# A change to a kernel

A Trainium2 kernel in Tile. Each change is traced through the code before it is run; then its result is given, and at the end why.

## The inputs

From the reference program:

~~~python
D_MODEL = 1024
BATCH = 1
SEQ = 512
DEPTH = 2
RET_HEADS = 4
RET_DK = 128
RET_DV = 128
FOX_HEADS = 8
FOX_DH = 64
D_FF = 2816
CHUNK = 128
Q_BLOCK = 128
ROPE_BASE = 10000.0
EPS = 1e-6
RET_QK = RET_HEADS * RET_DK
RET_V = RET_HEADS * RET_DV
FOX_W = FOX_HEADS * FOX_DH
IN_SPLITS = (RET_QK, RET_QK, RET_V, RET_V, FOX_W, FOX_W, FOX_W, FOX_HEADS, D_MODEL, D_MODEL)
IN_COLS = sum(IN_SPLITS)
kernel_name = "hybrid_retention_forgetting_attention_macaron"
_drawn_inputs = setup_inputs
def setup_inputs(seed: int = 0) -> dict:
    key = jax.random.key(seed)
    ks = jax.random.split(key, 16)
    f32 = jnp.float32
    def nrm(k, shape, fan_in):
        return jax.random.normal(k, shape, f32) * (fan_in ** -0.5)
    def gain(k, shape):
        return 1.0 + 0.02 * jax.random.normal(k, shape, f32)
    return {
        "x": jax.random.normal(ks[0], (BATCH, SEQ, D_MODEL), f32),
        "norm_ffn1": gain(ks[1], (DEPTH, D_MODEL)),
        "w_ffn1_in": nrm(ks[2], (DEPTH, D_MODEL, 2 * D_FF), D_MODEL),
        "w_ffn1_out": nrm(ks[3], (DEPTH, D_FF, D_MODEL), D_FF),
        "norm_mix": gain(ks[4], (DEPTH, D_MODEL)),
        "w_in": nrm(ks[5], (DEPTH, D_MODEL, IN_COLS), D_MODEL),
        "b_forget": jax.random.uniform(ks[6], (DEPTH, FOX_HEADS), f32, minval=1.0, maxval=4.0),
        "ret_norm": gain(ks[7], (DEPTH, RET_V)),
        "w_o_ret": nrm(ks[8], (DEPTH, RET_V, D_MODEL), RET_V),
        "w_o_fox": nrm(ks[9], (DEPTH, FOX_W, D_MODEL), FOX_W),
        "w_out": nrm(ks[10], (DEPTH, D_MODEL, D_MODEL), D_MODEL),
        "norm_ffn2": gain(ks[11], (DEPTH, D_MODEL)),
        "w_ffn2_in": nrm(ks[12], (DEPTH, D_MODEL, 2 * D_FF), D_MODEL),
        "w_ffn2_out": nrm(ks[13], (DEPTH, D_FF, D_MODEL), D_FF),
        "norm_final": gain(ks[14], (D_MODEL,)),
    }
def setup_inputs(seed=0):
    import zlib
    import numpy as np
    out = dict(_drawn_inputs(seed))
    spreads = {}
    factors = {'norm_ffn1': 3.833,
     'norm_mix': 2.747,
     'ret_norm': 6.456,
     'norm_ffn2': 5.226,
     'norm_final': 2.872}
    for name, (base, spread) in spreads.items():
        noise = np.random.default_rng([zlib.crc32(name.encode()), seed]).standard_normal(out[name].shape)
        drawn = base * np.exp(spread * noise) if base else spread * noise
        out[name] = __import__('jax').numpy.asarray(drawn.astype(out[name].dtype))
    for name, factor in factors.items():
        out[name] = (out[name] * factor).astype(out[name].dtype)
    return out
~~~

## The kernel

This version passes the check below. Lines that stand in the diff are not repeated here, as marked.

~~~python
from contextlib import ExitStack
import concourse.bass as bass
from concourse import mybir
from concourse._compat import with_exitstack
F32 = mybir.dt.float32
FR = mybir.dt.float32r
AF = mybir.ActivationFunctionType
ALU = mybir.AluOpType
AX = mybir.AxisListType
PSUM = bass.MemoryType.PSUM
DRAM = bass.MemoryType.DRAM
P = 128
T = 512
D = 1024
KD = D // P
TB = T // P
DEPTH = 2
DFF = 2816
NFF = DFF // P
FF_PARTS = ((0, 12), (12, 10))
RH = 4
FH = 8
FD = 64
EPS = 1e-6
NEG = -1e30
# ... lines 26 to 33 stand in the diff
    tc,
    x,
    norm_ffn1,
    w_ffn1_in,
    w_ffn1_out,
    norm_mix,
    w_in,
    b_forget,
    ret_norm,
    w_o_ret,
    w_o_fox,
    w_out,
    norm_ffn2,
    w_ffn2_in,
    w_ffn2_out,
    norm_final,
    c_cos,
# ... lines 51 to 57 stand in the diff
    nc = tc.nc
# ... lines 59 to 78 stand in the diff
    load(ident, c_ident)
    NV = 6 * KD + DEPTH * 4
    gvec = const.tile([P, P], F32, name="gvec")
    G.memset(gvec, 0.0)
    load(gvec[0:DEPTH * KD], norm_ffn1.rearrange("l (m p) -> (l m) p", p=P))
    gcol = const.tile([P, P], F32, name="gcol")
    ones = const.tile([P, P], F32, name="ones")
# ... lines 86 to 92 stand in the diff
        c = (n * DEPTH + l) * KD + m
        return gcol[:, c:c + 1]
    def rgain(l, h):
# ... lines 96 to 102 stand in the diff
        for n, v in ((1, norm_mix), (2, norm_ffn2)):
            load(
                gvec[n * DEPTH * KD:(n + 1) * DEPTH * KD, :],
                v.rearrange("l (m p) -> (l m) p", p=P),
# ... lines 107 to 118 stand in the diff
        S.copy(hi, src)
        (lo_eng or V).tensor_tensor(out=lo, in0=src, in1=hi.bitcast(F32), op=ALU.subtract)
    def rows(w, r0, r1, c0, c1):
        return w[r0:r1, c0:c1].rearrange("(k p) c -> p k c", p=P)
    def halves(nm, dims, idx):
        n = dims[0] * dims[1]
        res = []
        for i, a in enumerate(idx):
            h = wp.tile([P, 1024], FR, tag="wH", bufs=WB, name=f"wH_{nm}{i}")
            lo = wp.tile([P, 1024], FR, tag="wL", bufs=WB, name=f"wL_{nm}{i}")
            h3, l3 = (
                x[:, 0:n].rearrange("p (k c) -> p k c", k=dims[0]) for x in (h, lo)
            )
            split(a, h3, l3)
            res.append((h3, l3))
        return res
    def staged(nm, parts, nk, nc_):
        w = wp.tile([P, 2048], F32, tag="wst", bufs=2, name=f"wst_{nm}")
        w = w[:, 0:nk * nc_].rearrange("p (k c) -> p k c", k=nk)
        for ks, cs, src in parts:
            load(w[:, ks, cs], src)
        return w
    ALL = slice(None)
    def pair(nm, parts, nk=KD):
        w = staged(nm, parts, nk, 2 * P)
        return halves(nm, (nk, P), [w[:, :, j * P:(j + 1) * P] for j in range(2)])
    def cols2(w, c, r0=0, r1=D):
        return [(ALL, ALL, rows(w, r0, r1, c, c + 2 * P))]
    def mm3(o, wh, wl, mh, ml, first, last):
        PE.matmul(o, wh, mh, start=first, stop=False)
        PE.matmul(o, wh, ml, start=False, stop=False)
        PE.matmul(o, wl, mh, start=False, stop=last)
    def proj(o, w, mvH, mvL, k0=0, nk=KD, first=True, last=True):
        h, lo = w
        for k in range(nk):
            mm3(
                o, h[:, k0 + k], lo[:, k0 + k], mvH[k], mvL[k],
                first and k == 0, last and k == nk - 1,
            )
    def proj_tok(o, b, w, k0, nk, last_k, mvH, mvL):
        h, lo = w
        bs = slice(b * P, (b + 1) * P)
        for k in range(nk):
            kk = k0 + k
            PE.matmul(o, mvH[kk][:, bs], h[:, k], start=kk == 0, stop=False)
            PE.matmul(o, mvH[kk][:, bs], lo[:, k], start=False, stop=False)
            PE.matmul(o, mvL[kk][:, bs], h[:, k], start=False, stop=kk == last_k)
# ... lines 166 to 197 stand in the diff
    def rpow(sums, count, nm):
        n = sums.shape[1]
        ms, r = small([P, n], f"ms{nm}"), small([P, n], f"rs{nm}")
        V.tensor_scalar(
            out=ms, in0=sums, scalar1=1.0 / count, scalar2=EPS, op0=ALU.mult, op1=ALU.add
        )
        G.tensor_tensor(out=r, in0=ms, in1=mhalf[:, 0:n], op=ALU.pow)
# ... lines 205 to 211 stand in the diff
            c = (f0 + j) * P
            if j == 0 and first:
                cha, chb = first
            else:
                cha = pair(f"{nm}a{f0 + j}", cols2(w, c))
                chb = None
            sil = []
# ... lines 219 to 239 stand in the diff
        return uH, uL
    def lazy_stats():
        got = []
        def R():
            if not got:
                got.append(stats()[1])
            return got[0]
        return R
    def ffn(l, which, w_i, w_o, nxt, first=None):
        R = lazy_stats()
        for pi, (f0, nf) in enumerate(FF_PARTS):
            uH, uL = ffn_in(R, w_i[l], f0, nf, f"f{which}{l}", first if pi == 0 else None)
            if first and pi == 0:
# ... lines 253 to 259 stand in the diff
                        f"o{which}{l}_{f0}_{m0}_{q}",
                        cols2(w_o[l], m0 * P, r0, r0 + half * P), half,
                    )
                    for jj in range(2):
                        u0 = q * half
                        proj(
                            os_[jj], ch[jj], uH[u0:u0 + half], uL[u0:u0 + half],
                            nk=half, first=q == 0, last=q == 1,
                        )
                for jj in range(2):
                    m = m0 + jj
                    V.scalar_tensor_tensor(
                        out=xs[m], in0=os_[jj], scalar=0.5, in1=xs[m],
                        op0=ALU.mult, op1=ALU.add,
                    )
                    if pi == 1:
                        prep(nxt[0], nxt[1], m)
    def ffn_last(l, w_i, w_o):
        R = lazy_stats()
        xt = []
# ... lines 280 to 294 stand in the diff
                        )
                    S.copy(xt[b][n], o)
        def add(b, n, o, c0=0, c1=T):
            xv = xt[b][n][:, c0:c1]
            V.scalar_tensor_tensor(
                out=xv, in0=o, scalar=0.5, in1=xv, op0=ALU.mult, op1=ALU.add
            )
            return xv
        f0, nf = FF_PARTS[0]
# ... lines 304 to 310 stand in the diff
                w = staged(nm, [(ALL, ALL, rows(w_o[l], r0, r0 + 4 * P, n * T, (n + 1) * T))], 4, T)
                for i, wh in enumerate(halves(nm, (2, T), [w[:, 0:2], w[:, 2:4]])):
                    for b in range(TB):
                        proj_tok(os_[b], b, wh, k0 + 2 * i, 2, nf - 1, uH, uL)
            for b in range(TB):
                add(b, n, os_[b])
        f0, nf = FF_PARTS[1]
        uH, uL = ffn_in(R, w_i[l], f0, nf, f"f2{l}")
        wl = [[], []]
        for n in range(2):
            for k0 in range(0, nf, 4):
                nk = min(4, nf - k0)
                r0 = (f0 + k0) * P
                w = staged(
                    f"oz_{n}_{k0}",
# ... lines 326 to 342 stand in the diff
        def finish(b, cols):
            s1 = small([P, 1], "s1")
            V.tensor_reduce(out=s1, in_=ss[b][:, 0:cols], op=ALU.add, axis=AX.X)
            r1 = rpow(s1, D, "f")
            for n in range(2):
                if n == 0:
                    S.activation(xt[b][n], xt[b][n], AF.Copy, scale=r1)
                else:
                    V.tensor_scalar(
                        out=xt[b][n], in0=xt[b][n], scalar1=r1, scalar2=None, op0=ALU.mult
                    )
                load(out[0, b * P:(b + 1) * P, n * T:(n + 1) * T], xt[b][n])
        for b in range(TB - 1):
            out_block(b, 0)
        for b in range(TB - 1):
            out_block(b, 1, col=1)
            finish(b, 2)
        b = TB - 1
        out_block(b, 0)
        out_block(b, 1, 0, T // 2, col=1)
        out_block(b, 1, T // 2, T, col=2)
        finish(b, 3)
# ... lines 365 to 449 stand in the diff
                got.extend(pair(
                    f"fqk{l}{p}",
                    [(ALL, slice(0, P), rows(w, 0, D, C_FQ + p * P, C_FQ + (p + 1) * P)),
                     (ALL, slice(P, 2 * P), rows(w, 0, D, C_FK + p * P, C_FK + (p + 1) * P))],
# ... lines 454 to 537 stand in the diff
                if jj == 0:
                    c0 = (C_GR, C_GF)[gi]
# ... lines 540 to 546 stand in the diff
        rqks = {}
        sgs = {}
        yH, yL = [None] * RH, [None] * RH
        def rqk(h):
            got = []
# ... lines 552 to 558 stand in the diff
                CR, SR = rot
                if n == 0:
                    got.extend(pair(
                        f"rqk{l}{h}",
                        [(ALL, slice(0, P), rows(w, 0, D, C_RQ + h * P, C_RQ + (h + 1) * P)),
                         (ALL, slice(P, 2 * P), rows(w, 0, D, C_RK + h * P, C_RK + (h + 1) * P))],
# ... lines 565 to 576 stand in the diff
        def rgate(h0):
            got = []
            def one(jj):
                if jj == 0:
# ... lines 581 to 626 stand in the diff
            done = 0
            for i, f in enumerate(main):
                f()
                upto = (i + 1) * len(fill) // len(main)
# ... lines 631 to 650 stand in the diff
                 (slice(4, 8), ALL, rows(w_o_fox[l], 0, 4 * P, m * P, (m + 2) * P))],
# ... lines 652 to 700 stand in the diff
        V.tensor_copy(xs[m], o)
    class Pieces:
        def __init__(self, got, i):
            self.got, self.i = got, i
        def __getitem__(self, at):
            return self.got[at[1]][self.i]
    first = [[(Pieces(g, 0), Pieces(g, 1)) for g in gg] for gg in first]
    for l in range(DEPTH):
        ffn(l, 1, w_ffn1_in, w_ffn1_out, (1, l), first if l == 0 else None)
        mix(l)
        if l + 1 < DEPTH:
            ffn(l, 2, w_ffn2_in, w_ffn2_out, (0, l + 1))
        else:
            ffn_last(l, w_ffn2_in, w_ffn2_out)
def _tables():
    import numpy as np
    f = np.float32
    half = P // 2
    inv = np.power(f(10000.0), -np.arange(0, P, 2, dtype=f) / f(P)).astype(f)
    ang = (np.arange(T, dtype=f)[:, None] * inv[None, :]).astype(f)
    cos, sin = np.cos(ang).astype(f).T, np.sin(ang).astype(f).T
    c_cos = np.concatenate([cos, cos], 0)
    c_sin = np.concatenate([sin, -sin], 0)
    lg = np.log1p(-np.exp2(-5.0 - np.arange(RH)))
    diff = np.arange(T)[None, :] - np.arange(P)[:, None]
    dec = np.where(diff >= 0, np.exp(lg[:, None, None] * np.maximum(diff, 0)), 0.0) * P ** -0.5
    i = np.arange(P)
    return {
        "c_cos": np.ascontiguousarray(c_cos, dtype=f),
# ... lines 730 to 749 stand in the diff
        a = np.ascontiguousarray(inputs[name] if name in inputs else tables[name])
        arrays[f"in_{name}"] = a
        args.append(
            nc.dram_tensor(f"in_{name}", a.shape, mybir.dt.from_np(a.dtype), kind="ExternalInput").ap()
        )
    o = nc.dram_tensor("out_0", (1, T, D), F32, kind="ExternalOutput").ap()
    with tile.TileContext(nc) as tc:
        trunk(tc, *args, o)
    r = run_bass_kernel_spmd(nc, [arrays], core_ids=[0])
    return r.results[0]["out_0"]
~~~

## The check

Each version is built for the chip and then run in the instruction-level simulator with its race detector on. The run must end, and the outputs must be finite and agree with the reference within bounds. A version can fail by a data race, a semaphore race, a deadlock, NaN or inf, wrong values, a read of memory that it has not written, or a refusal by the build. The simulator fills memory that was never written with NaN and refuses most reads of bytes that still belong to an earlier tile. Tile gives a tile its slot at its first write; tiles of one tag take their slots in the order in which the code first writes them, while other ready work may be reordered; a deadlock over slots is found when the kernel is built. The race detector takes semaphore waits and drains, with what follows from them, as order. Queue order serves between TensorE's matmuls and transposes, except in the row-tile case below; on another engine it does not order a compute instruction's write after an earlier compute instruction's read, whatever the distance. It also counts as data races, when nothing orders them, two engines on one PSUM bank and 32-partition quadrant, reads included; two matmuls from different row tiles of one tiling mode into one bank and quadrant; and two Pool instructions in which different Q7 cores both read or both write the same 16 partitions, the cores being counted from each operand's start partition. A wait on an engine's compute instruction covers its earlier compute instructions. Most reads of SBUF or PSUM bytes last written under another tensor's name are refused, padding included.

## Change 1, to the kernel above

~~~diff
--- before.py
+++ after.py
@@ -26,8 +26,8 @@
 C_RQ, C_RK, C_RV, C_RG = 0, 512, 1024, 1536
 C_FQ, C_FK, C_FV, C_FF = 2048, 2560, 3072, 3584
 C_GR, C_GF = 3592, 4616
-NS = 78
-WB = 3
+SLOTS = {"x": 8, "xh": 16, "v": 8, "o": 8, "g": 8, "r": 3, "qk": 8, "a": 8, "t": 5}
+WB = 4
 @with_exitstack
 def trunk(
     ctx: ExitStack,
@@ -51,7 +51,6 @@
     c_sin,
     c_decay,
     c_mask,
-    c_tri,
     c_ident,
     out,
 ):
@@ -59,20 +58,23 @@
     V, S, G, PE = nc.vector, nc.scalar, nc.gpsimd, nc.tensor
     const = ctx.enter_context(tc.tile_pool(name="const", bufs=1))
     wp = ctx.enter_context(tc.tile_pool(name="wp", bufs=1))
-    sp = ctx.enter_context(tc.tile_pool(name="sp", bufs=NS))
+    sp = ctx.enter_context(tc.tile_pool(name="sp", bufs=1))
     tp = ctx.enter_context(tc.tile_pool(name="tp", bufs=2))
     dp = ctx.enter_context(tc.tile_pool(name="dp", bufs=2, space=DRAM))
     ps = ctx.enter_context(tc.tile_pool(name="ps", bufs=1, space=PSUM))
-    def st(name, dt=F32):
-        return sp.tile([P, T], dt, tag="s", name=name)
-    def blocks(name, dt=F32):
-        return st(name, dt).rearrange("p (b t) -> p b t", b=TB)
+    def st(tag, name, dt=F32):
+        return sp.tile([P, T], dt, tag=tag, bufs=SLOTS[tag], name=name)
+    def wide(name, dt=F32):
+        return sp.tile([P, 10 * P], dt, tag="wide", bufs=4, name=name)
+    def wide_pair(name):
+        t = wide(name, FR)
+        return t[:, 0:T], t[:, T:2 * T]
     def small(shape, name, dt=F32, bufs=2):
         return tp.tile(shape, dt, tag=name, bufs=bufs, name=name)
     def pst(tag, bufs, name):
         return ps.tile([P, T], F32, tag=tag, bufs=bufs, name=name)
-    def acc(name):
-        return pst("acc", 4, name)
+    def acc(name, other=False):
+        return pst("lg", 2, name) if other else pst("acc", 3, name)
     def load(dst, src):
         nc.sync.dma_start(dst, src)
     ident = const.tile([P, P], F32, name="ident")
@@ -86,7 +88,6 @@
     G.memset(ones, 1.0)
     mhalf = const.tile([P, TB], F32, name="mhalf")
     G.memset(mhalf, -0.5)
-    tri = const.tile([P, P], F32, name="tri")
     identR = const.tile([P, P], FR, name="identR")
     maskR = const.tile([P, P], FR, name="maskR")
     def gain(n, l, m):
@@ -96,7 +97,7 @@
         c = 6 * KD + l * 4 + h
         return gcol[:, c:c + 1]
     def gains(a, b):
-        o = pst("pt", 1, "gT")
+        o = pst("pt", 2, "gT")
         PE.transpose(o[:, 0:P], gvec, ident)
         V.tensor_copy(gcol[:, a:b], o[:, a:b])
     def rest_of_constants():
@@ -107,12 +108,11 @@
             )
         load(gvec[6 * KD:NV, :], ret_norm.rearrange("l (m p) -> (l m) p", p=P))
         gains(DEPTH * KD, NV)
-        load(tri, c_tri)
-        m32 = st("m32")
+        m32 = st("t", "m32")
         load(m32[:, 0:P], c_mask)
         S.copy(maskR, m32[:, 0:P])
         S.copy(identR, ident)
-    xs = [st(f"x{m}") for m in range(KD)]
+    xs = [st("x", f"x{m}") for m in range(KD)]
     xH, xL = [None] * KD, [None] * KD
     sqa = [None]
     def split(src, hi, lo, lo_eng=None):
@@ -166,32 +166,34 @@
     def prep(n, l, m, src=None):
         g = gain(n, l, m)
         src = xs[m] if src is None else src
-        xH[m], xL[m] = st(f"xH{m}", FR), st(f"xL{m}", FR)
+        xH[m], xL[m] = st("xh", f"xH{m}", FR), st("xh", f"xL{m}", FR)
         S.activation(xH[m], src, AF.Copy, scale=g)
         V.scalar_tensor_tensor(
             out=xL[m], in0=src, scalar=g, in1=xH[m].bitcast(F32),
             op0=ALU.mult, op1=ALU.subtract,
         )
-        sq = st(f"sq{m}")
+        sq = st("a", f"sq{m}")
         S.activation(sq, src, AF.Square)
         if m == 0:
             sqa[0] = sq
         else:
             G.tensor_tensor(out=sqa[0], in0=sqa[0], in1=sq, op=ALU.add)
     def to_dram(cols, n, nm):
-        o = pst("pt", 1, f"{nm}T")
+        o = pst("pt", 2, f"{nm}T")
         PE.transpose(o[0:n, 0:P], cols, ident)
         sb = small([P, P], "rowsT")
         V.tensor_copy(sb[0:n], o[0:n, 0:P])
         d = dp.tile([n, P], F32, tag=f"d{n}", name=f"{nm}_d")
         load(d, sb[0:n])
         return d
-    def bcast(d, r, nm):
-        t = st(nm)
-        load(t, d[r:r + TB].rearrange("(o b) t -> o (b t)", o=1).to_broadcast([P, T]))
+    def bcast(row, tag, nm):
+        t = st(tag, nm)
+        load(t, row.to_broadcast([P, T]))
         return t
-    def rstd(src, count, nm):
-        o = pst("sm", 1, f"{nm}s")
+    def flat(d):
+        return d.rearrange("(o b) t -> o (b t)", o=1)
+    def rstd(src, count, nm, tag="po", bufs=1):
+        o = pst(tag, bufs, f"{nm}s")
         for b in range(TB):
             PE.matmul(o[:, b:b + 1], src[:, b * P:(b + 1) * P], ones[:, 0:1], start=True, stop=True)
         return rpow(o[:, 0:TB], count, nm)
@@ -205,7 +207,12 @@
         return r
     def stats():
         rtok = rstd(sqa[0], D, "x")
-        return rtok, bcast(to_dram(rtok, TB, "r"), 0, "R")
+        return rtok, bcast(flat(to_dram(rtok, TB, "r")), "r", "R")
+    def u_pair(i):
+        if i < 4:
+            return wide_pair(f"u{i}")
+        tag = "o" if i < 8 else "v"
+        return st(tag, f"uH{i}", FR), st(tag, f"uL{i}", FR)
     def ffn_in(R, w, f0, nf, nm, first=None):
         uH, uL = [], []
         for j in range(0, nf, 2):
@@ -219,21 +226,20 @@
             for jj in range(2):
                 o = acc("pa")
                 proj(o, cha[jj], xH, xL)
-                t = st("t1")
+                t = st("t", "t1")
                 V.tensor_tensor(out=t, in0=o, in1=R(), op=ALU.mult)
-                s = st("sil")
+                s = st("a", "sil")
                 S.activation(s, t, AF.Silu)
                 sil.append(s)
             chb = chb or pair(f"{nm}b{f0 + j}", cols2(w, DFF + c))
             for jj in range(2):
-                o = acc("pb")
+                o = acc("pb", True)
                 proj(o, chb[jj], xH, xL)
-                t = st("t2")
+                t = st("t", "t2")
                 V.tensor_tensor(out=t, in0=o, in1=R(), op=ALU.mult)
-                u = st("u")
+                u = st("t", "u")
                 G.tensor_tensor(out=u, in0=t, in1=sil[jj], op=ALU.mult)
-                h = st(f"uH{j + jj}", FR)
-                lo = st(f"uL{j + jj}", FR)
+                h, lo = u_pair(j + jj)
                 split(u, h, lo, G)
                 uH.append(h)
                 uL.append(lo)
@@ -253,7 +259,7 @@
                 rest_of_constants()
             half = nf // 2
             for m0 in range(0, KD, 2):
-                os_ = [acc("po"), acc("po")]
+                os_ = [acc("po", m0 % 4 == 2) for _ in range(2)]
                 for q in range(2):
                     r0 = (f0 + q * half) * P
                     ch = pair(
@@ -280,15 +286,15 @@
         gf = []
         def turn():
             for n in range(2):
-                g = st(f"gf{n}")
+                g = st("r", f"gf{n}")
                 load(
                     g, norm_final[n * T:(n + 1) * T].rearrange("(o d) -> o d", o=1).to_broadcast([P, T])
                 )
                 gf.append(g)
             for b in range(TB):
-                xt.append([st(f"xt{b}{n}") for n in range(2)])
+                xt.append([st("g", f"xt{b}{n}") for n in range(2)])
                 for n in range(2):
-                    o = pst("lg", 2, "xtp")
+                    o = pst("pt", 2, "xtp")
                     for m in range(4):
                         PE.transpose(
                             o[:, m * P:(m + 1) * P], xs[n * 4 + m][:, b * P:(b + 1) * P], ident
@@ -304,7 +310,7 @@
         uH, uL = ffn_in(R, w_i[l], f0, nf, f"f2{l}")
         turn()
         for n in range(2):
-            os_ = [acc(f"po{b}") for b in range(TB)]
+            os_ = [acc(f"po{b}", b % 2 == n) for b in range(TB)]
             for k0 in range(0, nf, 4):
                 r0 = (f0 + k0) * P
                 nm = f"ol_{f0}_{n}_{k0}"
@@ -326,17 +332,19 @@
                     [(ALL, ALL, rows(w_o[l], r0, r0 + nk * P, n * T, (n + 1) * T))], nk, T,
                 )
                 for k in range(nk):
-                    hi, lo = st("ozH", FR), st("ozL", FR)
+                    i = k0 + k
+                    tag = (("x", "qk", "v"), ("xh", "xh", "a"))[n][i // 4]
+                    hi, lo = st(tag, "ozH", FR), st(tag, "ozL", FR)
                     split(w[:, k], hi, lo)
                     wl[n].append((hi, lo))
         ss = [small([P, 4], f"ss{b}", bufs=1) for b in range(TB)]
         def out_block(b, n, c0=0, c1=T, col=0):
-            o = acc(f"pz{b}{n}")
+            o = acc(f"pz{b}{n}", b % 2 == n)
             for k in range(nf):
                 h, lo = (x.unsqueeze(1)[:, :, c0:c1] for x in wl[n][k])
                 proj_tok(o[:, 0:c1 - c0], b, (h, lo), k, 1, nf - 1, uH, uL)
             xv = add(b, n, o[:, 0:c1 - c0], c0, c1)
-            sq = st("sqf")
+            sq = st("a", "sqf")
             S.activation(sq[:, c0:c1], xv, AF.Square, accum_out=ss[b][:, col:col + 1])
             eng = G if b < TB - 1 else V
             eng.tensor_tensor(out=xv, in0=xv, in1=gf[n][:, c0:c1], op=ALU.mult)
@@ -365,85 +373,65 @@
     def mix(l):
         w = w_in[l]
         rtok = rstd(sqa[0], D, "x")
+        R = bcast(flat(to_dram(rtok, TB, "r")), "r", "R")
         def vproj(c0, nm):
-            os_ = []
             vH, vL = [], []
-            def part(q):
-                if q == 0:
-                    os_.extend(acc(f"pv{b}") for b in range(TB))
-                r0 = q * T
-                n = f"{nm}{l}{q}"
-                wt = staged(n, [(ALL, ALL, rows(w, r0, r0 + T, c0, c0 + T))], 4, T)
-                for i, wh in enumerate(halves(n, (2, T), [wt[:, 0:2], wt[:, 2:4]])):
-                    for b in range(TB):
-                        proj_tok(os_[b], b, wh, q * 4 + 2 * i, 2, KD - 1, xH, xL)
-                if q == 1:
-                    for b in range(TB):
-                        h, lo = st("vH", FR), st("vL", FR)
-                        S.activation(h, os_[b], AF.Copy, scale=rtok[:, b:b + 1])
-                        V.scalar_tensor_tensor(
-                            out=lo, in0=os_[b], scalar=rtok[:, b:b + 1], in1=h.bitcast(F32),
-                            op0=ALU.mult, op1=ALU.subtract,
-                        )
-                        vH.append(h)
-                        vL.append(lo)
-            return vH, vL, [lambda: part(0), lambda: part(1)]
+            ws = []
+            def part(b):
+                if b == 0:
+                    for q in range(2):
+                        r0 = q * T
+                        n = f"{nm}{l}{q}"
+                        wt = staged(n, [(ALL, ALL, rows(w, r0, r0 + T, c0, c0 + T))], 4, T)
+                        ws.extend(halves(n, (2, T), [wt[:, 0:2], wt[:, 2:4]]))
+                o = acc("pv")
+                for i, wh in enumerate(ws):
+                    proj_tok(o, b, wh, 2 * i, 2, KD - 1, xH, xL)
+                h, lo = st("v", "vH", FR), st("v", "vL", FR)
+                S.activation(h, o, AF.Copy, scale=rtok[:, b:b + 1])
+                V.scalar_tensor_tensor(
+                    out=lo, in0=o, scalar=rtok[:, b:b + 1], in1=h.bitcast(F32),
+                    op0=ALU.mult, op1=ALU.subtract,
+                )
+                vH.append(h)
+                vL.append(lo)
+            return vH, vL, [lambda b=b: part(b) for b in range(TB)]
         wf = small([P, KD, FH], "wf")
         load(wf, rows(w, 0, D, C_FF, C_FF + FH))
-        wfH, wfL = small([P, KD, FH], "wfH", FR), small([P, KD, FH], "wfL", FR)
-        split(wf, wfH, wfL)
-        bf = small([P, FH], "bf")
-        load(bf, b_forget[l:l + 1, :].to_broadcast([P, FH]))
-        of = pst("sm", 1, "of")
-        for b in range(TB):
-            bs = slice(b * P, (b + 1) * P)
-            o = of[:, b * FH:(b + 1) * FH]
-            for k in range(KD):
-                PE.matmul(o, xH[k][:, bs], wfH[:, k], start=k == 0, stop=False)
-                PE.matmul(o, xH[k][:, bs], wfL[:, k], start=False, stop=False)
-                PE.matmul(o, xL[k][:, bs], wfH[:, k], start=False, stop=k == KD - 1)
+        bf = small([FH, 1], "bf")
+        load(bf, b_forget[l].rearrange("(h o) -> h o", o=1))
+        ws = []
+        for q in range(2):
+            t = st("a", "wfs", FR)
+            G.memset(t.bitcast(F32), 0.0)
+            t = t.rearrange("p (k c) -> p k c", k=4)
+            split(wf[:, 4 * q:4 * q + 4], t[:, :, 0:FH], t[:, :, 32:32 + FH])
+            ws.append(t)
+        of = pst("po", 1, "of")
+        for k in range(KD):
+            wk = ws[k // 4][:, k % 4]
+            PE.matmul(of, wk, xH[k], start=k == 0, stop=False)
+            PE.matmul(of, wk, xL[k], start=False, stop=k == KD - 1)
         fvH, fvL, fv_units = vproj(C_FV, "fv")
-        R = bcast(to_dram(rtok, TB, "r"), 0, "R")
-        for f in fv_units:
+        for f in fv_units[0:2]:
             f()
-        z = small([P, TB, FH], "z")
-        V.tensor_tensor(
-            out=z, in0=of[:, 0:TB * FH].rearrange("p (b h) -> p b h", b=TB),
-            in1=rtok.unsqueeze(2).to_broadcast([P, TB, FH]), op=ALU.mult,
-        )
-        V.tensor_tensor(
-            out=z, in0=z, in1=bf.unsqueeze(1).to_broadcast([P, TB, FH]), op=ALU.add
-        )
-        nz = small([P, TB, FH], "nz")
-        V.tensor_scalar(out=nz, in0=z, scalar1=-1.0, scalar2=None, op0=ALU.mult)
-        V.tensor_tensor(out=nz, in0=nz, in1=z, op=ALU.min)
-        ez = small([P, TB, FH], "ez")
-        S.activation(ez, nz, AF.Exp)
-        lz = small([P, TB, FH], "lz")
-        S.activation(lz, ez, AF.Ln, bias=1.0)
-        logf = small([P, TB, FH], "logf")
-        V.tensor_scalar(out=logf, in0=z, scalar1=0.0, scalar2=None, op0=ALU.min)
-        V.tensor_tensor(out=logf, in0=logf, in1=lz, op=ALU.subtract)
-        oc = pst("sm", 1, "oc")
-        for b in range(TB):
-            for b2 in range(b + 1):
-                PE.matmul(
-                    oc[:, b * FH:(b + 1) * FH], tri if b2 == b else ones, logf[:, b2],
-                    start=b2 == 0, stop=b2 == b,
-                )
-        ctok = small([P, FH, TB], "ctok")
-        V.tensor_scalar(
-            out=ctok.rearrange("p h b -> p b h"),
-            in0=oc[:, 0:TB * FH].rearrange("p (b h) -> p b h", b=TB),
-            scalar1=-1.0, scalar2=None, op0=ALU.mult,
-        )
-        cd = to_dram(ctok.rearrange("p h b -> p (h b)"), FH * TB, "c")
-        def fm(o, nm, mul):
-            t = st(nm)
-            V.tensor_tensor(out=t, in0=o, in1=mul, op=ALU.mult)
-            return t
+        z = st("t", "z")[0:FH]
+        V.tensor_copy(z, of[32:32 + FH])
+        V.tensor_tensor(out=z, in0=of[0:FH], in1=z, op=ALU.add)
+        V.tensor_tensor(out=z, in0=z, in1=R[0:FH], op=ALU.mult)
+        V.tensor_scalar(out=z, in0=z, scalar1=bf, scalar2=None, op0=ALU.add)
+        lz = st("t", "lz")[0:FH]
+        V.scalar_tensor_tensor(out=lz, in0=z, scalar=-1.0, in1=z, op0=ALU.mult, op1=ALU.min)
+        S.activation(lz, lz, AF.Exp)
+        S.activation(lz, lz, AF.Ln, bias=1.0)
+        V.scalar_tensor_tensor(out=z, in0=z, scalar=0.0, in1=lz, op0=ALU.min, op1=ALU.subtract)
+        one = st("a", "one")[0:FH]
+        G.memset(one, 1.0)
+        V.tensor_tensor_scan(lz, one, z, 0.0, ALU.mult, ALU.subtract)
+        cd = dp.tile([FH, T], F32, tag="dc", name="c_d")
+        load(cd, lz)
         oH, oL = [None] * 4, [None] * 4
-        qk = {}
+        qs, ks = {}, {}
         def fqk(p):
             got = []
             def fq():
@@ -454,84 +442,82 @@
                 ))
                 o = acc("pq")
                 proj(o, got[0], xH, xL)
-                q = st("qt")
+                q = st("t", "qt")
                 V.scalar_tensor_tensor(
                     out=q, in0=o, scalar=FD ** -0.5, in1=R, op0=ALU.mult, op1=ALU.mult
                 )
-                qs = []
                 for hh in range(2):
-                    qq = st(f"q{hh}", FR)
+                    qq = st("qk", f"q{hh}", FR)
                     a, b = slice(hh * 64, hh * 64 + 64), slice(64 - hh * 64, 128 - hh * 64)
                     S.copy(qq[a], q[a])
                     G.tensor_tensor(out=qq[b], in0=q[a], in1=qq[a].bitcast(F32), op=ALU.subtract)
-                    qs.append(qq)
-                qk[p] = [qs]
+                    qs[2 * p + hh] = qq
             def fk():
                 o = acc("pk")
                 proj(o, got[1], xH, xL)
                 for hh in range(2):
                     a = slice(hh * 64, hh * 64 + 64)
-                    kd = st(f"kd{hh}")
+                    kd = st("t", f"kd{hh}")
                     for b in (slice(0, 64), slice(64, 128)):
                         V.tensor_tensor(out=kd[b], in0=o[a], in1=R[a], op=ALU.mult)
-                    k1, k2 = st(f"k1{hh}", FR), st(f"k2{hh}", FR)
+                    k1, k2 = st("qk", f"k1{hh}", FR), st("qk", f"k2{hh}", FR)
                     split(kd, k1, k2, G)
-                    qk[p].append((k1, k2))
+                    ks[2 * p + hh] = (k1, k2)
             return [fq, fk]
-        def attend(p):
-            env = {}
-            def begin():
-                env["neg"] = [bcast(cd, (2 * p + hh) * TB, f"neg{hh}") for hh in range(2)]
-                env["tok"] = blocks("otok")
-            def block(i, hh):
-                h = 2 * p + hh
-                n = (i + 1) * P
-                ts_ = slice(i * P, (i + 1) * P)
-                q = qk[p][0][hh]
-                k1, k2 = qk[p][1 + hh]
-                lg = pst("lg", 2, "lg")
-                PE.matmul(lg[:, :n], q[:, ts_], k1[:, :n], start=True, stop=False)
-                PE.matmul(lg[:, :n], q[:, ts_], k2[:, :n], start=False, stop=False)
-                PE.matmul(lg[:, ts_], identR, maskR, start=False, stop=True)
-                lgs = st("lgs")
-                mn = small([P, 1], "mn", bufs=4)
-                V.tensor_tensor_reduce(
-                    out=lgs[:, :n], in0=lg[:, :n], in1=env["neg"][hh][:, :n], op0=ALU.add,
-                    op1=ALU.min, scale=-1.0, scalar=3.0e38, accum_out=mn,
-                )
-                pr = st("pr")
-                ls = small([P, 1], "ls", bufs=4)
-                S.activation(pr[:, :n], lgs[:, :n], AF.Exp, bias=mn, scale=-1.0, accum_out=ls)
-                rl = small([P, 1], "rl", bufs=4)
-                V.reciprocal(rl, ls)
-                pt = pst("pt", 1, "ptr")
-                for j in range(i + 1):
-                    js = slice(j * P, (j + 1) * P)
-                    PE.transpose(pt[:, js], pr[:, js], ident)
-                pH, pL = st("pH", FR), st("pL", FR)
-                split(pt[:, :n], pH[:, :n], pL[:, :n])
-                po = pst("sm", 1, "pov")
-                vs = slice(h * FD, (h + 1) * FD)
-                for j in range(i + 1):
-                    js = slice(j * P, (j + 1) * P)
-                    PE.matmul(po[:, :FD], pH[:, js], fvH[j][:, vs], start=j == 0, stop=False)
-                    PE.matmul(po[:, :FD], pH[:, js], fvL[j][:, vs], start=False, stop=False)
-                    PE.matmul(po[:, :FD], pL[:, js], fvH[j][:, vs], start=False, stop=j == i)
-                S.activation(
-                    env["tok"][:, i, hh * FD:(hh + 1) * FD], po[:, :FD], AF.Copy, scale=rl
-                )
-            def end():
-                pt = pst("pt", 1, "oT")
-                for i in range(TB):
-                    PE.transpose(pt[:, i * P:(i + 1) * P], env["tok"][:, i], ident)
-                oH[p], oL[p] = st("oH", FR), st("oL", FR)
-                split(pt, oH[p], oL[p])
-            units = [lambda i=i, hh=hh: block(i, hh) for i in range(TB) for hh in range(2)]
-            first, last = units[0], units[-1]
-            units[0] = lambda: (begin(), first())
-            units[-1] = lambda: (last(), end())
-            return units
+        soft, pos = {}, {}
+        last_exp = []
+        def probs(h, i):
+            if i == 0:
+                soft[h] = (wide(f"pr{h}"), bcast(cd[h:h + 1], "a", f"neg{h}"))
+            pr, neg = soft[h]
+            k1, k2 = ks[h]
+            n = (i + 1) * P
+            ts_ = slice(i * P, n)
+            lg = pst("lg", 2, "lg")
+            PE.matmul(lg[:, :n], qs[h][:, ts_], k1[:, :n], start=True, stop=False)
+            PE.matmul(lg[:, :n], qs[h][:, ts_], k2[:, :n], start=False, stop=False)
+            PE.matmul(lg[:, ts_], identR, maskR, start=False, stop=True)
+            o0 = i * (i + 1) // 2 * P
+            e = pr[:, o0:o0 + n]
+            mn = small([P, 1], "mn", bufs=4)
+            V.tensor_tensor_reduce(
+                out=e, in0=lg[:, :n], in1=neg[:, :n], op0=ALU.add,
+                op1=ALU.min, scale=-1.0, scalar=3.0e38, accum_out=mn,
+            )
+            ls = small([P, 1], "ls", bufs=4)
+            ins = S.activation(e, e, AF.Exp, bias=mn, scale=-1.0, accum_out=ls)
+            last_exp[:] = [ins.ins]
+            rl = small([P, 1], "rl", bufs=4)
+            V.reciprocal(rl, ls)
+            V.tensor_scalar(out=e, in0=e, scalar1=rl, scalar2=None, op0=ALU.mult)
+        def weigh(h, j):
+            p, hh = h // 2, h % 2
+            pr = soft[h][0]
+            n = T - j * P
+            pt = pst("pt", 2, "ptr")
+            for i in range(j, TB):
+                o0 = (i * (i + 1) // 2 + j) * P
+                PE.transpose(pt[:, (i - j) * P:(i - j + 1) * P], pr[:, o0:o0 + P], ident)
+            pH, pL = st("a", "pH", FR), st("a", "pL", FR)
+            split(pt[:, :n], pH[:, :n], pL[:, :n])
+            if j == 0:
+                pos[h] = pst("po", 1, "po")
+            po = pos[h]
+            vs = slice(p * P, (p + 1) * P)
+            mm3(
+                po[:, j * P:], fvH[j][:, vs], fvL[j][:, vs], pH[:, :n], pL[:, :n],
+                j == 0, j == TB - 1,
+            )
+            if j == TB - 1:
+                if hh == 0:
+                    oH[p], oL[p] = st("o", "oH", FR), st("o", "oL", FR)
+                r = slice(hh * 64, hh * 64 + 64)
+                split(po[r], oH[p][r], oL[p][r])
         gates = {}
+        def gated(o, tag, nm):
+            t = st(tag, nm)
+            V.tensor_tensor(out=t, in0=o, in1=R, op=ALU.mult)
+            return t
         def gate(gi, m0):
             got = []
             def one(jj):
@@ -540,7 +526,7 @@
                     got.extend(pair(f"g{l}{gi}{m0}", cols2(w, c0 + m0 * P)))
                 o = acc("pg")
                 proj(o, got[jj], xH, xL)
-                gates[gi, m0 + jj] = fm(o, "gt", R)
+                gates[gi, m0 + jj] = gated(o, "g", "gt")
             return [lambda: one(0), lambda: one(1)]
         rvH, rvL, rv_units = vproj(C_RV, "rv")
         rot = []
@@ -552,7 +538,7 @@
             def one(n):
                 if not rot:
                     for nm, src in (("CR", c_cos), ("SR", c_sin)):
-                        t = st(nm)
+                        t = st("r", nm)
                         load(t, src)
                         G.tensor_tensor(out=t, in0=t, in1=R, op=ALU.mult)
                         rot.append(t)
@@ -565,12 +551,12 @@
                     ))
                 o = acc("prq")
                 proj(o, got[n], xH, xL)
-                a, bb = st("ra"), st("rb")
+                a, bb = st("t", "ra"), st("t", "rb")
                 V.tensor_tensor(out=a, in0=o, in1=CR, op=ALU.mult)
                 V.tensor_tensor(out=bb[0:64], in0=o[64:128], in1=SR[64:128], op=ALU.mult)
                 V.tensor_tensor(out=bb[64:128], in0=o[0:64], in1=SR[0:64], op=ALU.mult)
                 G.tensor_tensor(out=a, in0=a, in1=bb, op=ALU.add)
-                hi, lo = st("rqH", FR), st("rqL", FR)
+                hi, lo = st("qk", "rqH", FR), st("qk", "rqL", FR)
                 split(a, hi, lo, G)
                 rqks[h, n] = (hi, lo)
             return [lambda: one(0), lambda: one(1)]
@@ -581,46 +567,45 @@
                     got.extend(pair(f"rg{l}{h0}", cols2(w, C_RG + h0 * P)))
                 o = acc("prg")
                 proj(o, got[jj], xH, xL)
-                sgs[h0 + jj] = fm(o, "sg", R)
+                sgs[h0 + jj] = gated(o, "g", "sg")
             return [lambda: one(0), lambda: one(1)]
+        last_silu = []
         def retain(h):
-            env = {"s": []}
+            env = {}
             def score(j):
                 if j == 0:
-                    env["dec"] = st("dec")
+                    env["dec"] = st("a", "dec")
                     load(env["dec"], c_decay[:, h])
+                    env["ro"] = pst("po", 1, "ro")
                 (qH, qL), (kH, kL) = rqks[h, 0], rqks[h, 1]
                 js = slice(j * P, (j + 1) * P)
                 n = T - j * P
                 sc = pst("lg", 2, "sc")
                 mm3(sc[:, :n], kH[:, js], kL[:, js], qH[:, j * P:], qL[:, j * P:], True, True)
-                s = st("s")
+                s = st("a", "s")
                 V.tensor_tensor(out=s[:, :n], in0=sc[:, :n], in1=env["dec"][:, :n], op=ALU.mult)
-                hi, lo = st("sH", FR), st("sL", FR)
-                split(s[:, :n], hi[:, :n], lo[:, :n], G)
-                env["s"].append((hi, lo))
+                sH, sL = st("a", "sH", FR), st("a", "sL", FR)
+                split(s[:, :n], sH[:, :n], sL[:, :n], G)
+                es = slice(h * P, (h + 1) * P)
+                mm3(
+                    env["ro"][:, j * P:], rvH[j][:, es], rvL[j][:, es], sH[:, :n], sL[:, :n],
+                    j == 0, j == TB - 1,
+                )
             def post():
-                ro = pst("pt", 1, "ro")
-                es = slice(h * P, (h + 1) * P)
-                for j in range(TB):
-                    n = T - j * P
-                    sH, sL = env["s"][j]
-                    mm3(
-                        ro[:, j * P:], rvH[j][:, es], rvL[j][:, es], sH[:, :n], sL[:, :n],
-                        j == 0, j == TB - 1,
-                    )
-                osb = st("osb")
-                S.copy(osb, ro)
-                sq = st("rsq")
+                osb = st("a", "osb")
+                S.copy(osb, env["ro"])
+                sq = st("a", "rsq")
                 S.activation(sq, osb, AF.Square)
-                rb = bcast(to_dram(rstd(sq, P, "h"), TB, "rr"), 0, "rb")
+                rb = bcast(flat(to_dram(rstd(sq, P, "h", "pt", 2), TB, "rr")), "a", "rb")
                 V.scalar_tensor_tensor(
                     out=osb, in0=osb, scalar=rgain(l, h), in1=rb, op0=ALU.mult, op1=ALU.mult
                 )
                 sg = sgs[h]
-                S.activation(sg, sg, AF.Silu)
+                with tc.issue_after(last_exp[0]):
+                    ins = S.activation(sg, sg, AF.Silu)
+                last_silu[:] = [ins.ins]
                 G.tensor_tensor(out=osb, in0=osb, in1=sg, op=ALU.mult)
-                yH[h], yL[h] = st("yH", FR), st("yL", FR)
+                yH[h], yL[h] = wide_pair(f"y{h}")
                 split(osb, yH[h], yL[h], G)
             return [lambda j=j: score(j) for j in range(TB)] + [post]
         def interleave(main, fill):
@@ -631,20 +616,34 @@
                 while done < upto:
                     fill[done]()
                     done += 1
-        for f in fqk(0):
+        def step(h):
+            res = []
+            for i in range(TB):
+                if h < FH:
+                    res.append(lambda i=i: probs(h, i))
+                if h > 0:
+                    res.append(lambda i=i: weigh(h - 1, i))
+            return res
+        for f in fqk(0) + fv_units[2:]:
             f()
-        interleave(attend(0), fqk(1) + gate(0, 0))
-        interleave(attend(1), fqk(2) + gate(0, 2))
-        interleave(attend(2), fqk(3) + gate(0, 4))
-        interleave(attend(3), rv_units + rqk(0) + rgate(0))
-        interleave(retain(0), rqk(1) + gate(0, 6))
-        interleave(retain(1), rqk(2) + rgate(2))
+        interleave(step(0) + step(1), fqk(1) + rgate(0))
+        interleave(step(2) + step(3), fqk(2) + rgate(2))
+        interleave(step(4) + step(5), fqk(3) + gate(0, 0))
+        interleave(step(6) + step(7), gate(0, 2) + rqk(0))
+        interleave(step(8), rv_units)
+        interleave(retain(0), rqk(1))
+        interleave(retain(1), rqk(2))
         interleave(retain(2), rqk(3))
-        interleave(retain(3), [])
+        interleave(retain(3), gate(1, 0) + gate(1, 2))
         mH, mL = [], []
+        def m_pair(m):
+            if m < 4:
+                return st("v", f"mH{m}", FR), st("v", f"mL{m}", FR)
+            return st("qk", f"mH{m}", FR), st("qk", f"mL{m}", FR)
         for m in range(0, KD, 2):
-            for f in gate(1, m):
-                f()
+            if m >= 4:
+                for f in gate(0, m) + gate(1, m):
+                    f()
             ch = pair(
                 f"wo{l}{m}",
                 [(slice(0, 4), ALL, rows(w_o_ret[l], 0, 4 * P, m * P, (m + 2) * P)),
@@ -652,49 +651,51 @@
             )
             for jj in range(2):
                 g0, g1 = gates[0, m + jj], gates[1, m + jj]
-                S.activation(g0, g0, AF.Sigmoid)
-                S.activation(g1, g1, AF.Sigmoid)
-                o1 = acc("pyf")
+                with tc.issue_after(last_silu[0]):
+                    S.activation(g0, g0, AF.Sigmoid)
+                    S.activation(g1, g1, AF.Sigmoid)
+                o1 = acc("pyf", True)
                 proj(o1, ch[jj], oH, oL, k0=4, nk=4)
                 V.tensor_tensor(out=g1, in0=o1, in1=g1, op=ALU.mult)
-                o2 = acc("pyr")
+                o2 = acc("pyr", True)
                 proj(o2, ch[jj], yH, yL, nk=4)
                 V.tensor_tensor(out=g0, in0=o2, in1=g0, op=ALU.mult)
                 G.tensor_tensor(out=g0, in0=g0, in1=g1, op=ALU.add)
-                hi, lo = st(f"mH{m + jj}", FR), st(f"mL{m + jj}", FR)
+                hi, lo = m_pair(m + jj)
                 split(g0, hi, lo, G)
                 mH.append(hi)
                 mL.append(lo)
         for m in range(0, KD, 2):
             ch = pair(f"wo2{l}{m}", cols2(w_out[l], m * P))
             for jj in range(2):
-                o = acc("pw")
+                o = acc("pw", m % 4 == 2)
                 proj(o, ch[jj], mH, mL)
                 V.tensor_tensor(out=xs[m + jj], in0=o, in1=xs[m + jj], op=ALU.add)
                 prep(2, l, m + jj)
     first = [([], []), ([], [])]
     def first_weights(q):
         for which in range(2):
-            t = st("w0")
+            t = st("o", "w0")
             c = which * DFF
             load(
                 t.rearrange("p (k c) -> p k c", k=2),
                 rows(w_ffn1_in[0], 2 * q * P, (2 * q + 2) * P, c, c + 2 * P),
             )
-            hi, lo = st("w0H", FR), st("w0L", FR)
+            tag = ("v", "qk")[which]
+            hi, lo = st(tag, "w0H", FR), st(tag, "w0L", FR)
             split(t, hi, lo)
             for k in range(2):
                 for jj in range(2):
                     s = slice((2 * k + jj) * P, (2 * k + jj + 1) * P)
                     first[which][jj].append((hi[:, s], lo[:, s]))
     for m in range(KD):
-        xi = blocks("xi")
+        xi = st("g", "xi").rearrange("p (b t) -> p b t", b=TB)
         load(xi, x[0, :, m * P:(m + 1) * P].rearrange("(b p) c -> p b c", p=P))
         if m == 0:
             gains(0, DEPTH * KD)
         if m % 2 == 0:
             first_weights(m // 2)
-        o = pst("acc" if m % 2 else "lg", 4 if m % 2 else 2, "xT")
+        o = pst("pt", 2, "xT") if m % 2 else pst("lg", 2, "xT")
         for b in range(TB):
             PE.transpose(o[:, b * P:(b + 1) * P], xi[:, b], ident)
         prep(0, 0, m, o)
@@ -730,20 +731,21 @@
         "c_sin": np.ascontiguousarray(c_sin, dtype=f),
         "c_decay": np.ascontiguousarray(dec.transpose(1, 0, 2), dtype=f),
         "c_mask": np.where(i[None, :] <= i[:, None], 0.0, NEG).astype(f),
-        "c_tri": (i[:, None] <= i[None, :]).astype(f),
         "c_ident": np.eye(P, dtype=f),
     }
 _INS = [
     "x", "norm_ffn1", "w_ffn1_in", "w_ffn1_out", "norm_mix", "w_in", "b_forget", "ret_norm",
     "w_o_ret", "w_o_fox", "w_out", "norm_ffn2", "w_ffn2_in", "w_ffn2_out", "norm_final",
 ]
-_CONSTS = ["c_cos", "c_sin", "c_decay", "c_mask", "c_tri", "c_ident"]
+_CONSTS = ["c_cos", "c_sin", "c_decay", "c_mask", "c_ident"]
 def kernel(**inputs):
     import numpy as np
     import concourse.bacc as bacc
     import concourse.tile as tile
     from concourse.bass_utils import run_bass_kernel_spmd
-    nc = bacc.Bacc("TRN2", target_bir_lowering=False, num_devices=1)
+    nc = bacc.Bacc(
+        "TRN2", target_bir_lowering=False, num_devices=1, dynamic_dma_scratch_size=1024
+    )
     tables = _tables()
     arrays, args = {}, []
     for name in _INS + _CONSTS:
~~~

### Trace

1. Hunks in order.
- Constants: `NS=78` becomes `SLOTS` (nine tags); `WB` goes from 3 to 4.
- Pools: `st` takes a tag; `wide` has 4 slots of 5120 bytes; `acc` has 3 banks, or borrows `lg` (2); `pt` goes to 2 banks; `sm` goes and `po` (1) comes.
- `tri` goes; `m32` and `xs` take tags.
- `prep`, `to_dram`, `bcast`, `rstd`, `stats`: tags and a row argument; `u_pair` spreads the u tiles over `wide`, `o`, `v`.
- `ffn_in`, `ffn`, `ffn_last`: tags and bank choice.
- `mix`: `vproj` becomes one part per token block, all parts sharing `ws`; the forget gate is feature-major with a scan; attention becomes `probs`/`weigh`.
- `gated`, `rqk`, `rgate`, `retain`: tags, `issue_after`, scores accumulated straight into `ro`.
- Schedule: `fqk(0) + fv_units[2:]`, then interleaves; `m_pair`; `wo` and `wo2` banks.
- First weights and the x transposes: tags. `kernel`: `dynamic_dma_scratch_size=1024`.

2. Does SBUF hold this? The nine tags total 8+16+8+8+8+3+8+8+5 = 72 tiles of 2048 bytes, 147456. `wide` adds 20480; `wH` and `wL` 2·4·4096 = 32768; `wst` 16384: 217088. Const holds six 512-byte tiles and `mhalf`, about 3104. The printed small tiles (`rowsT` 1024, `wf` 512, the rest narrow) come to about 2560. Total about 222752. Per partition 224 KiB is active (229376); if the scratch argument is per partition, 228352 remain. It fits with about 5.5 KiB.

3. PSUM: `acc` 3 + `lg` 2 + `pt` 2 + `po` 1 = 8 banks, exactly the eight of a partition.

4. `u_pair`: i 0..3 take 4 `wide`; i 4..7 take 8 `o`; i 8..11 take 8 `v`. First weights hold 8 `v` until the first `pa` products and 8 `qk` until the first `pb` products, both at j=0; i=8 comes at j=8. Closed.

5. `ffn_last` bank choice: with `b % 2 == n`, n=0 puts b=0,2 in `lg` and b=1,3 in `acc`: two each, within 2 and 3. `ozH` pairs for n=0 use 8 `x` (free after the turn), 8 `qk`, and 4 `v` beside the 4 `v` of u8 and u9: 8. For n=1 they use 16 `xh` and 4 `a`. These counts fit.

6. Forget gate: is anything unwritten read? `G.memset(t.bitcast(F32), 0.0)` covers the weight tile before `split` writes columns 0:8 and 32:40, so `of` has all 128 rows. `z` is written from `of[32:32 + FH]` at partition start 32, then added to `of[0:FH]`: one PSUM input per VectorE instruction, as the Trainium skill's PSUM page requires. `lz` is min(-z, z), then exp, ln(1+e); `z` becomes min(z,0)-lz = log f; the scan does 1·state - log f, giving the negated cumulative sum that `neg` needs. The values hold.

7. `vproj`, first call, layer 0. At b=0 the loop over q calls `ws.extend(halves(n, (2, T), [wt[:, 0:2], wt[:, 2:4]]))` twice. Each `halves` writes two `wH` and two `wL`. So `ws` has 4 `wH` and 4 `wL`, all `WB` = 4 slots of each tag. Every part runs `for i, wh in enumerate(ws)` and reads all four. When are they released? Only after the last accessor, the matmuls of part(3).

8. The call order is `for f in fv_units[0:2]` (parts 0 and 1), then `for f in fqk(0) + fv_units[2:]`: fq, fk, part(2), part(3). The fq unit calls `got.extend(pair(...))`, whose `halves` writes two further `wH` and two further `wL`: numbers 5 and 6 of the tag counted from `ws`. No slot is free: numbers 1 to 4 wait for part(3). So the copy into number 5 waits for part(3)'s matmuls.

9. Can part(2) and part(3) be moved ahead of fq? They are later in the code, but other ready work may be reordered, and their inputs `ws`, `xH`, `xL` are there. Their outputs are `o = acc("pv")`, tag `acc`. The first writes of that tag run in code order: pv0, pv1, pq (`o = acc("pq")` in fq), pk (fk), pv2, pv3. The first write to pq is `proj(o, got[0], xH, xL)`, which reads `wH` number 5; pk reads number 6. So pv2 cannot be first written before pk, pk needs `wH` number 6, that needs a `ws` slot, and that slot needs pv3's matmuls.

10. Does the size of `acc` break the loop? Three banks let pv0, pv1 and pq stand together, and the evacuations of pv0 and pv1 into `vH`/`vL` are free to run. A free bank does not help, because the tag's order still puts pq and pk before pv2. The `other` argument, which would move a tile to `lg`, is given neither by `acc("pv")` nor by `acc("pq")` and `acc("pk")`. Could fq's pair use another tag? The printed `halves` has only `tag="wH", bufs=WB` and `tag="wL", bufs=WB`. The cycle stands: wH5 → part(3) → pv3 after pq → wH5.

11. The lines of `fq` between `got = []` and the pair's parts are partly printed: `got.extend(pair(f"fqk{l}{p}", ...` sits there as the first product's weights, and `proj(o, got[0], xH, xL)` uses it. Nothing there can release `ws`.

12. Remaining places. `rv_units` run inside `interleave(step(8), rv_units)`, four `weigh` units with four parts and no `pair` between, so that call has no such cycle. The `qk` tag: fk for pair 1 comes after probs(0,3), which frees three of the four slots needed; the fourth waits for probs(1,1..3), which use `lg`, `pr` and small tiles and no later `qk` tile, so it resolves. `g`: 4 `sg` + 4 gates = 8, then gate(1,0..3) take the `sg` slots as each post frees them. `weigh`: j=0 writes all 512 columns of `po` with start, later j narrower columns within them, so accumulation is sound.

13. Weighing: values, space and banks close. The `wH`/`acc` cycle in the first `mix` is certain on every schedule that keeps the tag order, and it is met when the build assigns slots, before any simulated run. The forecast is a deadlock over slots.

Verdict before the run: it deadlocks (chance of passing: 10 in 100).

### Result

The version deadlocked.

~~~text
DeadlockException: Deadlock detected!
Tile wH_fqk000_2762 (needed by I-2764, InstTensorCopy from kernel.py::119) is waiting for a slot of tag 'wH' of pool 'wp' (bufs=4); all of that tag's slots are held by wH_fv000_2668, wH_fv001_2672, wH_fv010_2678, wH_fv011_2682.
Tile wst_rg00_3090 (needed by I-3091, InstDMACopy from kernel.py::79) is waiting for a slot of tag 'wst' of pool 'wp' (bufs=2); all of that tag's slots are held by wst_fqk00_2759, wst_fqk01_2936.
If the tiles on a line above must be live at the same time, raise bufs= for their tag or give some of them another tag.
  line 758, in kernel: with tile.TileContext(nc) as tc:
~~~

## Trying a fix

Steps 7 to 10 found it: `wH_fqk000_2762` waits for tag 'wH' (bufs=4) held by the four `wH_fv...` tiles of `ws`, and the pending splits keep `wst_fqk00_2759` and `wst_fqk01_2936` from `wst_rg00_3090`. Parts 2 and 3 must precede `fqk(0)`; raising `WB` would cost scarce SBUF.

~~~diff
--- before.py
+++ after.py
@@ -625,5 +625,5 @@
                     res.append(lambda i=i: weigh(h - 1, i))
             return res
-        for f in fqk(0) + fv_units[2:]:
+        for f in fv_units[2:] + fqk(0):
             f()
         interleave(step(0) + step(1), fqk(1) + rgate(0))
~~~

The `acc` order becomes pv0, pv1, pv2, pv3, pq, pk. No part needs a new `wH` tile, so all four finish and `ws` frees its slots before `fqk(0)` needs one. The four parts fill exactly 8 `v` slots. Space and banks are unchanged. In `interleave(step(8), rv_units)` each `weigh(7, j)` frees the `v` pair that part j takes. The risk is a fault hidden until now, in the forget gate, the scan or the SBUF total. Chance of passing: 77 in 100.

The patched version passed the check.

The run confirms that `fv_units[2:]` before `fqk(0)` cures the deadlock for the check; the patched version was not run on a chip. The forecast's "No part needs a new `wH` tile" is false for part 0, which writes the four of `ws`; parts 1 to 3 write none. The patch gives up `fqk(0)`'s place ahead of parts 2 and 3 in the `acc` order, and no other part of the change.

## Why change 1 failed

The rule that decides the case is one of Tile, settled beforehand: tiles of one tag are first written in code order, and a slot is free again only after its tile's last accessor.

Before the change, each part of `vproj` staged its own weights and used them up in its own matmuls, and the loop `for f in fv_units:` ran both parts before `fqk(0)`. No later part kept a weight slot, so `WB = 3` was enough.

On a chip. The build stops while the instructions are being ordered, so no program exists and nothing reaches a chip.

The trace in hindsight. The forecast was right, and by the true cause. Steps 7 to 9 decided it.

Step 12's `qk` count holds by the printed lines: pair 0 holds six of the 8 slots, pair 1's `fq` takes the other two, and after `probs(0, 3)` the slots of `q0`, `k10` and `k20` are free, three of the four that `fk` writes.

Step 2's limit of 228352 bytes rests on its reading of the scratch argument as per partition. Step 11 wrongly calls the lines of `fq` partly printed: the kernel and the diff together print them all, and its conclusion stands. The patched version, which differs from the failing one in a single loop header, passes, and so settles for the check that SBUF and the PSUM banks suffice, and that `u_pair`, the gate's values and the `rv_units` order hold. It does not prove the byte total itself.

To carry over. When staged weights become shared by several deferred units, count the slots they hold until the last unit. Then check that every tile of the same tag requested between the units finds a slot beside those, where another tag's first-write order keeps the later units from moving ahead.
